# A change to a kernel

A Trainium2 kernel in raw Bass. Each change is traced through the code before it is run; then its result is given, and at the end why.

## The inputs

From the reference program:

~~~python
D_MODEL = 1024
BATCH = 1
SEQ = 256
DEPTH = 2
MOBA_HEAD_DIM = 128
MOBA_HEADS = D_MODEL // (2 * MOBA_HEAD_DIM)
MOBA_BLOCK = 256
MOBA_TOPK = 3
MOBA_QBLOCK = 32
GLA_DV = 128
GLA_HEADS = D_MODEL // (2 * GLA_DV)
GLA_DK = GLA_DV // 2
GLA_GATE_RANK = 16
GLA_GATE_NORM = 16.0
GLA_CHUNK = 64
GDN_DK = 128
GDN_DV = 128
GDN_HEADS = D_MODEL // GDN_DV
GDN_CONV = 4
GDN_CHUNK = 64
RPE_BUCKETS = 32
RPE_MAX_DIST = 2048
N_EXPERTS = 64
TOP_K = 6
N_GROUPS = 8
TOPK_GROUPS = 4
D_EXPERT = 256
D_SHARED = 256
ROUTED_SCALE = 2.5
MOE_BLOCK = 128
DEEPNORM_ALPHA = float((2 * DEPTH) ** 0.25)
DEEPNORM_BETA = float((8 * DEPTH) ** -0.25)
LN_EPS = 1e-5
NORM_EPS = 1e-6
N_EVEN = (DEPTH + 1) // 2
N_ODD = DEPTH // 2
MOBA_W = MOBA_HEADS * MOBA_HEAD_DIM
GLA_QK_W = GLA_HEADS * GLA_DK
GLA_V_W = GLA_HEADS * GLA_DV
EVEN_SPLITS = (MOBA_W, MOBA_W, MOBA_W, GLA_QK_W, GLA_QK_W, GLA_V_W, GLA_V_W, GLA_GATE_RANK)
EVEN_IN = sum(EVEN_SPLITS)
EVEN_MIX = MOBA_W + GLA_V_W
GRID_W = 64
def setup_inputs(seed=0):
    out = dict(first_inputs(seed))
    for name, value in second_inputs(seed + 1).items():
        if name != "x":
            out[name + "_2"] = value
    return out
def setup_inputs(seed=0):
    import zlib
    import numpy as np
    out = dict(_drawn_inputs(seed))
    spreads = {}
    factors = {'rpe_bias': 4.466,
     'ev_gk_w2': 4.68,
     'ev_gk_b': 8.0,
     'ev_norm': 8.0,
     'od_a_log': 3.877,
     'od_dt_bias': 3.18,
     'od_norm': 21.715,
     'ctx_2': 5.701,
     'b_mod_2': 5.454,
     'pool_scale_2': 5.573,
     'q_norm_g_2': 8.0,
     'k_norm_g_2': 8.0,
     'hy_conv_b_2': 8.0,
     'hy_b1_2': 8.0,
     'hy_b2_2': 5.433,
     'hy_freq_2': 8.0}
    for name, (base, spread) in spreads.items():
        noise = np.random.default_rng([zlib.crc32(name.encode()), seed]).standard_normal(out[name].shape)
        drawn = base * np.exp(spread * noise) if base else spread * noise
        out[name] = jnp.asarray(drawn.astype(out[name].dtype))
    for name, factor in factors.items():
        out[name] = (out[name] * factor).astype(out[name].dtype)
    return out
~~~

## The kernel

This version passes the check below. Parts that the changes do not touch are left out, as marked.

~~~python
import math
from contextlib import ExitStack
import numpy as np
import concourse.bass as bass
from concourse import mybir
F32 = mybir.dt.float32
ACT = mybir.ActivationFunctionType
ALU = mybir.AluOpType
AX = mybir.AxisListType
D = 1024
T = 256
NE = 64
ALPHA = float(4 ** 0.25)
FIXED = 4
TURN = "SS" + "QP" * 3 + "P" + "QP" * 6 + "Q"
BLOCKS = []
for kind in TURN:
    at = BLOCKS[-1][0] + BLOCKS[-1][1] if BLOCKS else 0
    BLOCKS.append((at, 4, 32) if kind == "Q" else (at, 2, 64))
NB = len(BLOCKS)
SHARED_AT = 10
LN_EXP = "natural_log_exp_and_others"
def shape_constants():
# ... lines 24 to 33 left out
    key = np.where(np.arange(NE) < FIXED, 1e6 - 1e5 * np.arange(NE), 63.0 - np.arange(NE))
    rank, rows, light = np.zeros(NE), np.zeros(NE), 0
    heavy = FIXED
    for kind, (p0, n, r) in zip(TURN, BLOCKS):
# ... lines 38 to 40 left out
    for kind, (p0, n, r) in zip(TURN, BLOCKS):
# ... lines 42 to 45 left out
    for kind, (p0, n, r) in zip(TURN, BLOCKS):
# ... lines 47 to 57 left out
    for b in (1, 2, 4, 8, 16, 32):
        pair = (p[:, None] // (2 * b)) == (p[None, :] // (2 * b))
# ... lines 60 to 74 left out
    row = (t // 64).astype(np.float32)
# ... lines 76 to 122 left out
    first = ("ident", "flip", "ones", "eps", "incl", "same", "before", "iota", "krow", "rank", "rows", "kcol", "level", "incl2", "after2", "ident2",
             "hot", "rset")
    order = list(first) + [n for n in blk if n not in first]
    at, cols, lo = {}, 0, 0
    for n in order:
        at[n] = (cols, blk[n].shape[1])
        cols += blk[n].shape[1]
        if n == first[-1]:
            lo = cols
# ... lines 132 to 144 left out
class Ticks:
    def __init__(self, events, name):
        self.ev, self.name, self.n, self.now = events, name, {}, None
        events.who.append(self)
    def up(self, kind, *key):
        name = STAGE.get(kind.split("_")[0], kind)
        s = self.ev.sem(f"{name}_{self.name}")
        self.n[name] = self.n.get(name, 0) + 1
        self.now = (s, self.n[name])
        self.ev.table[kind, key] = self.now
        return s, 1
    def also(self, kind, *key):
        self.ev.table[kind, key] = self.now
    def arrive(self, s, *key):
        self.n[s] = self.n.get(s, 0) + 16
        self.ev.table["landed", key] = (self.ev.sem(s), self.n[s])
# ... lines 161 to 168 left out
class Banks:
# ... lines 170 to 173 left out
        self.ids, self.i, self.freed = list(range(8)), 0, {}
    def take(self, key, *freed_by):
        b = self.ids[self.i % len(self.ids)]
        self.i += 1
        before = self.freed.get(b, ())
        self.freed[b] = freed_by
        self.of[key] = b
        return b, before
class Slots:
# ... lines 183 to 186 left out
        self.ids, self.i, self.held = list(range(NS)), 0, {}
    def take(self, key):
        s = self.ids[self.i % len(self.ids)]
        self.i += 1
        before = self.held.get(s)
# ... lines 192 to 195 left out
def build(nc, A, out, at, lo, tab_at):
    ctx = ExitStack()
    with ctx:
        def sb(name, shape, dt=F32):
            return ctx.enter_context(nc.sbuf_tensor(name, shape, dt))
# ... lines 201 to 204 left out
            return sems[name]
        ev = Events(sem)
# ... lines 207 to 213 stand in the diff
        hma = sb("hma", [128, 3, 2048])
        hT = hma[:, 0, :].rearrange("p (a b) -> p a b", b=T)
        misc = hma[:, 1, :]
        acc = hma[:, 2, :].rearrange("p (a b) -> p a b", a=2)
        slab = sb("slab", [128, 9, 2048])
        cs = sb("cs", [128, 3, 8])
        mods = sb("mods", [128, 18, 8])
# ... lines 221 to 226 stand in the diff
        flags = sb("flags", [1, 2], mybir.dt.int32)
        order = sb("order", [1, 2, NE], mybir.dt.int32)
        stat = sb("stat", [128, 4, 16])
        gds = sb("gds", [128, 15, 16])
        nrm = sb("nrm", [128, 2, 12])
        wP = sb("wP", [128, 16, 128])
# ... lines 233 to 235 left out
        def K(name):
            c0, n = at[name]
            return cst[:, c0:c0 + n]
# ... lines 239 to 247 left out
        ident, flip, ones = K("ident"), K("flip"), K("ones")
# ... lines 249 to 263 left out
        def pair(v):
            return v.rearrange("p (m n) -> p m n", m=2)
        def mm(e, o, lhsT, rhs, start, stop, skip=False):
            return e.matmul(o, lhsT, rhs, start=start, stop=stop, skip_group_check=skip)
# ... lines 268 to 270 left out
        def afn(e, o, i, fn, scale=1.0, bias=0.0, acc=None):
            return e.activation(o, i, fn, bias=bias, scale=scale, accum_out=acc)
        def ts(e, o, a, s1, s2, op0, op1=None):
            if s2 is None:
                return e.tensor_scalar(o, a, s1, None, op0)
            return e.tensor_scalar(o, a, s1, s2, op0, op1)
        def bank(*key):
            return ps[banks.of.get(key, 0)]
        def fill_bank(e, key, *freed_by):
            b, before = banks.take(key, *freed_by)
            for x in before:
                e.wait_ge(*on(*x))
            return ps[b]
# ... lines 284 to 290 stand in the diff
            s, before = slots.take(key)
            if before is not None:
                e.wait_ge(*on("used", before))
# ... lines 294 to 297 left out
        def load_out(e, kind, w, order=(0, 1, 2, 3)):
            for q in order:
                load(e, (kind, q), w[q])
        def proj_f(e, key, n, rhs, freed_by, ready=None):
            u = unit(key, 8, n)
            p = fill_bank(e, key, freed_by)
            e.wait_ge(*on("landed", key))
# ... lines 305 to 312 left out
        def proj_t(e, key, n, lhs, freed_by, ready=None):
            u = unit(key, 8, n)
            p = fill_bank(e, key, freed_by)
            e.wait_ge(*on("landed", key))
# ... lines 317 to 323 left out
        YB = (4, 5, 6, 7)
        def Y(j):
            return ps[YB[j // 2]][:, (j % 2) * 256:(j % 2) * 256 + 256]
        def down(e, key, rhs, first, last):
            u = unit(key, 2, 1024)
            e.wait_ge(*on("landed", key))
# ... lines 330 to 335 left out
        def take_y(e, freed_by):
            for b in YB:
                for x in banks.freed.get(b, ()):
                    e.wait_ge(*on(*x))
                banks.freed[b] = (freed_by,)
            banks.ids, banks.i = [0, 1, 2, 3], 0
        def YT(m, f):
            return ps[YB[2 * m + f]][:, :]
        def take_yt(e, kind):
            for b, (m, f) in zip(YB, ((0, 0), (0, 1), (1, 0), (1, 1))):
                for x in banks.freed.get(b, ()):
# ... lines 347 to 352 stand in the diff
                    mm(e, YT(m, f)[:, j * 128:j * 128 + 128], xT[:, 4 * f + j, m * 128:m * 128 + 128], ident, j == 0, False,
                       True)
        def give_y():
            banks.ids, banks.i = [4, 5, 6, 7, 0, 1, 2, 3], 0
        def out_pe(e, kind, src, ready, res, between=None, order=(0, 1, 2, 3)):
            take_y(e, ("y_res", res))
            for i, q in enumerate(order):
# ... lines 360 to 364 left out
        def out_rows_pe(e, kind, src, ready, res, between=None, order=(0, 1, 2, 3)):
# ... lines 366 to 387 left out
        def rows_pe(e, kind, cols, ready=None):
# ... lines 389 to 397 left out
        def rows_act(e, kind, dst, freed_by=()):
            for f in range(2):
# ... lines 400 to 403 left out
                afn(e, dst[f], bank("g_row", kind, f)[:, :], ACT.Copy).then_inc(*C.up("g_rowc", kind, f))
        def scale_dve(e, kind, q, res, rows):
            u = unit((kind, q), 2, 1024)
            e.wait_ge(*on("landed", (kind, q)))
# ... lines 408 to 412 left out
        TASKS = [(r, 0, False) for r in range(12)] + [(12, 1, False), (13, 1, False), (12, 2, True), (13, 2, True),
# ... lines 414 to 421 left out
        def ada_steps(e, tasks):
            for n in tasks:
                c, total = TASKS[n][1], acc[:, n % 2, :]
                for k in range(8):
                    q, i = k // 2, k % 2
                    w = ada_at(n, q)[:, i * 1024:i * 1024 + 1024]
                    if i == 0:
                        e.wait_ge(*on("landed", ("ada", n, q)))
                    if k == 0:
                        if n > 1:
                            e.wait_ge(*on("ada_col", n - 2))
                        t = ts(e, total, w, cs[:, c, 0:1], None, ALU.mult)
                    else:
                        e.wait_ge(*on("ada_sum", n, k - 1))
                        t = e.scalar_tensor_tensor(total, w, cs[:, c, k:k + 1], total, ALU.mult, ALU.add)
                    t.then_inc(*V.up("ada_sum", n, k))
# ... lines 438 to 442 left out
        def ada_pool(e, tasks, first=True):
# ... lines 444 to 452 left out
        def ada_pe(e, n):
            p = fill_bank(e, ("ada_col", n), ("mods", n))
            e.wait_ge(*on("ada_sum", n, 7))
            for k in range(8):
                t = mm(e, p[:, k:k + 1], acc[:, n % 2, k * 128:k * 128 + 128], one_f, True, True, True)
            t.then_inc(*P.up("ada_col", n))
        def ada_dve(e, n):
            r, _, of_ctx = TASKS[n]
            one = 1.0 if r in (1, 4, 7, 10, 13, 16) else 0.0
            dst = modc[:, r - 12, :] if of_ctx else mods[:, r, :]
            e.wait_ge(*on("ada_col", n))
            e.scalar_tensor_tensor(dst, bank("ada_col", n)[:, 0:8], one, modb[:, r, :], ALU.add, ALU.add).then_inc(
# ... lines 465 to 478 left out
        def start_act(e):
            e.wait_ge(*on("landed", "tab_in"))
# ... lines 481 to 487 left out
        def start_dve(e):
# ... lines 489 to 492 left out
            e.wait_ge(*on("landed", "x"))
# ... lines 494 to 505 left out
        def rstd_act(e, kind, src, sq, eps, ready, rs, rs_free, between=None):
# ... lines 507 to 518 left out
        def heads_act(e, kind, x, n, sq, rn, scale, ready, rn_free=None):
# ... lines 520 to 524 left out
        def roots_act(e, kind, n, rn, scale, rn_free=None):
# ... lines 526 to 534 left out
        def heads_pe(e, kind, n, sq, between=None):
            for i in range(n // 2):
                p = fill_bank(e, ("h_sum", kind, i), ("h_ln", kind, i))
                e.wait_ge(*on("h_sq", kind, i))
                mm(e, p[:, :], ones, sq[:, 2 * i:2 * i + 2, :], True, True).then_inc(*P.up("h_sum", kind, i))
# ... lines 540 to 544 left out
        def stats_dve(e, kind, m, about_zero=False, between=None):
# ... lines 546 to 562 left out
        def res_dve(e, kind, vi, l, hbase, hsec, f):
# ... lines 564 to 574 left out
            def centre(m):
# ... lines 576 to 578 left out
                ts(e, n_tok[:, m, 0:512], YT(m, 0), n_mv[:, m, 0:1], n_rstd[:, m, 0:1], ALU.subtract,
                   ALU.mult).then_inc(*V.up("n_n", kind, m, 0))
            def turned(m):
# ... lines 582 to 588 left out
                t.then_inc(*V.up("n_x" if hbase is None else "n_h", kind, m, 0))
# ... lines 590 to 595 left out
        def res_pe(e, kind, last, rows=None):
            if rows is not None:
                rows_pe(e, *rows)
            for m in range(2):
                for f in range(2):
                    p = fill_bank(e, ("n_t", kind, m, f), ("n_x", kind, m, f), ("n_x" if last else "n_h", kind, m, f))
                    e.wait_ge(*on("n_n", kind, m, f))
# ... lines 603 to 607 left out
        def res_act(e, kind, last, rows=None, freed_by=()):
            g0, b0, g1, b1 = (comb[:, i, :] for i in range(4))
            def centre(m):
                e.wait_ge(*on("n_nm", kind, m))
                afn(e, n_tok[:, m, 512:1024], YT(m, 1), ACT.Identity, scale=n_rstd[:, m, 0:1],
                    bias=n_nm[:, m, 0:1]).then_inc(*C.up("n_n", kind, m, 1))
# ... lines 614 to 655 left out
        def even_sp(e):
            for n, i in enumerate(E_ORDER):
                if n == 2:
                    e.dma_start(cst[:, 0:lo], A["consts"][:, 0:lo]).then_inc(*Q.arrive("in", "in"))
                load(e, ("e_proj", i), A["ev_glr"] if i == 12 else A["ev_in"][i])
            load_out(e, "e_out", A["ev_out"], E_OUT)
        def even_pool(e):
            e.wait_ge(*on("e_tabc"))
            e.dma_start(scr.ap(), rs_t[0:4, 0, :]).then_inc(*G.arrive("tab", "tab"))
            e.wait_ge(*on("landed", "tab"))
# ... lines 666 to 802 left out
        def even_act(e):
# ... lines 804 to 811 left out
            def weighed(h):
                e.wait_ge(*on("e_pv", h))
                afn(e, e_mix[:, h, :], bank("e_pv", h)[:, 0:256], ACT.Copy).then_inc(*C.up("e_mx", h))
            def chunk(c):
                e.wait_ge(*on("g_o", c))
                afn(e, g_oT[:, :, c * 64:c * 64 + 64],
                    bank("g_o", c)[:, 0:256].rearrange("p (h i) -> p h i", h=4), ACT.Copy).then_inc(*C.up("g_oT", c))
# ... lines 819 to 825 left out
            e.wait_ge(*on("landed", "in"))
# ... lines 827 to 853 left out
        def even_dve(e):
            def proj(i, dst, rows=128, cols=512, tokens=False):
                e.wait_ge(*on("e_proj", i))
                p = bank("e_proj", i)[0:rows, 0:cols]
                e.tensor_copy(dst, pair(p) if tokens else p).then_inc(*V.up("e_ev", i))
            def softmax(h):
                for q in (2 * h, 2 * h + 1):
                    e.wait_ge(*on("e_sc", q))
                    e.tensor_reduce(stat[:, 0, q:q + 1], bank("e_sc", q)[:, 0:256], AX.X, ALU.max,
                                    negate=True).then_inc(*V.up("e_max", q))
# ... lines 864 to 902 left out
            e.tensor_tensor_scan(flat(gb), K("rset"), flat(gz), 0.0, ALU.mult, ALU.add).then_inc(*V.up("dve"))
# ... lines 904 to 920 left out
            for m in range(2):
                e.wait_ge(*on("g_a", m, 3))
                e.tensor_tensor(g_aT[:, 4 * m:4 * m + 4, :], bank("g_a", m)[:, :].rearrange("p (h i) -> p h i", h=4),
                                bc(K("incl"), 4), ALU.mult).then_inc(*V.up("g_am", m))
# ... lines 925 to 970 left out
        r_sc, r_sel, r_gm = rtm[:, 0, :, :], rtm[:, 1, :, :], rtm[:, 2, :, 0:8]
        r_neg = rtm[:, 4, :, 16:24]
        r_cut = rtm[:, 3:6, :, :].rearrange("p a m e -> p (a m e)")
        r_over, r_past, r_w = rtm[:, 5, :, :], rtm[:, 4, :, :], rtm[:, 0, :, :]
        r_msk = S(6, 2048)[:, 1792:1920].rearrange("p (m e) -> p m e", m=2)
        r_rk = S(6, 2048)[:, 1920:2048].rearrange("p (m e) -> p m e", m=2)
        r_half = S(4, 2048)[0:64, :]
        r_kr, r_gt, r_pi = (r_half[:, 64 * i:64 * i + 64] for i in range(3))
        r_kc, r_rc = r_half[:, 192:193], r_half[:, 193:194]
        r_mT, r_rT, r_t, r_sT = (r_half[:, 256 * i:256 * i + 256] for i in range(1, 5))
        m_sh = S(6, 2048)[:, 768:1280].rearrange("p (a n) -> p a n", a=2)
# ... lines 982 to 985 left out
        m_G = [S(3, 2048)[:, 256 * i:256 * i + 256].rearrange("p (m n) -> p m n", m=2) for i in range(2)]
        m_PW = [S(3, 2048)[:, 512 + 256 * i:768 + 256 * i].rearrange("p (m n) -> p m n", m=2) for i in range(2)]
# ... lines 988 to 991 left out
        def router_dve(e, l):
            s4 = rtS[:, :, 0:64]
            gs = rtG[:, :, 0:8]
            def chain(i):
                i.then_inc(*V.up("dve"))
                e.wait_ge(*V.now)
# ... lines 998 to 1030 left out
                i = e.match_replace(r_cut[:, 80 * m:80 * m + 66], rt8[:, m, 0, :], rtS[:, m, :], -3e38)
            chain(i)
            for m in range(2):
# ... lines 1034 to 1039 stand in the diff
            chain(e.reciprocal(rt8[:, :, 1, 1:2], rt8[:, :, 1, 0:1]))
# ... lines 1041 to 1070 stand in the diff
            e.tensor_tensor(r_past, r_rk, bc(K("rows"), 2), ALU.subtract).then_inc(*V.up("dve"))
            e.wait_ge(*V.now)
            e.tensor_reduce(rt8[:, 0, 2, 0:1], r_past, AX.XY, ALU.max).then_inc(*V.up("m_top", l))
        def over_ranks_dve(e, l):
            def chain(i):
                i.then_inc(*V.up("dve"))
                e.wait_ge(*V.now)
            e.wait_ge(*on("m_topt", l))
            e.tensor_reduce(rt8[0:1, 0, 2, 1:2], bank("m_topt", l)[0:1, 0:128], AX.X, ALU.max).then_inc(
# ... lines 1080 to 1083 left out
            chain(e.tensor_tensor(r_over, r_over, r_w, ALU.mult))
        def by_row(v, q):
            p0, n, rows = BLOCKS[q]
            return v[:, :, p0:p0 + n].unsqueeze(3).broadcast_to([128, 2, n, rows])
        def of_block(v, q):
            return v.rearrange("p m (x r) -> p m x r", r=BLOCKS[q][2])
        def chosen_dve(e, l, q):
            p0, n, rows = BLOCKS[q]
# ... lines 1092 to 1103 stand in the diff
            e.wait_ge(*on("m_G", l, q))
            for kk in range(4):
                k = 4 * half + kk
                for m in range(2):
                    t = mm(e, p[:, kk * 128:kk * 128 + 128], n_tok[:, m, k * 128:k * 128 + 128], m_G[q % 2][:, m, :],
                           m == 0, m == 1)
            t.then_inc(*P.up("m_xg", l, q, half))
        def gather_act(e, l, q):
            e.wait_ge(*on("m_xg", l, q, 0))
            if q == 1:
                e.wait_ge(*on("m_shv", l, 1))
# ... lines 1115 to 1118 left out
        def gather_dve(e, l, q):
            e.wait_ge(*on("m_xg", l, q, 1))
            for k in range(4, 8):
                t = ts(e, m_xl[q % 2][:, k, :], bank("m_xg", l, q, 1)[:, (k - 4) * 128:(k - 4) * 128 + 128],
                       comb[:, 2, k:k + 1], comb[:, 3, k:k + 1], ALU.mult, ALU.add)
            t.then_inc(*V.up("m_xl", l, q, 1))
        def scatter_pe(e, l, q, m):
            for f in range(2):
                e.wait_ge(*on("m_ysc", l, q, f))
                t = mm(e, YT(m, f), m_tp[:, q % 2, 256 + m * 128:384 + m * 128], m_ys[:, q % 2, f * 512:f * 512 + 512],
                       False, q == NB - 1, True)
                if q == NB - 1:
                    t.then_inc(*P.up("y_out", f"m{l}", m, f))
            if m and q < NB - 1:
                t.then_inc(*P.up("m_y", l, q))
            elif m:
                P.also("m_y", l, q)
        def moe_sp(e, l, own, opening):
# ... lines 1137 to 1143 stand in the diff
                if x is not None:
                    slots.held.pop(s, None)
# ... lines 1146 to 1154 left out
            for q, (p0, n, rows) in enumerate(BLOCKS):
# ... lines 1156 to 1160 left out
                if p0 == FIXED:
                    e.wait_ge(*on("m_ord", l))
                rows_of = [bass.ds(0 if ev.dry else v, 128) for v in
                           ([128 * x for x in range(p0, p0 + n)] if p0 < FIXED else
                            [e.value_load(order[0:1, l, x:x + 1], min_val=0, max_val=128 * (NE - 1))
                             for x in range(p0, p0 + n)])]
                for part in (0, 4, "d"):
                    for x in range(n):
                        src = A["moe_d"][l] if part == "d" else A["moe_gu"][l, part // 4]
# ... lines 1170 to 1183 stand in the diff
            mm(e, p[0:64, 128:256], r_msk[:, 1, :], K("before"), False, True)
            for m in range(2):
                t = tr(e, p[0:64, 256 + m * 128:384 + m * 128], r_msk[:, m, :])
            t.then_inc(*P.up("m_rank", l))
        def weights_pe(e, l):
            p = fill_bank(e, ("m_selt", l), ("m_sT", l))
            e.wait_ge(*on("m_selr", l))
# ... lines 1191 to 1206 stand in the diff
            for m in range(2):
                for kk in range(2):
                    t = mm(e, YT(m, j // 4)[:, (j % 4) * 128:(j % 4) * 128 + 128], m_shh[:, kk, m * 128:m * 128 + 128],
# ... lines 1210 to 1215 stand in the diff
            for m in range(2):
                for k in range(8):
                    if k % 4 == 0:
                        e.wait_ge(*on("n_h", h, m, k // 4))
# ... lines 1220 to 1251 stand in the diff
                p = fill_bank(e, ("m_gu", l, q), ("m_hh", l, q))
                e.wait_ge(*on("m_xl", l, q, 0))
                for k in range(8):
# ... lines 1255 to 1257 left out
                    for i, x in enumerate(es):
                        u = unit(("m_w", l, x, k0), 4, 512)
                        if k == k0:
                            e.wait_ge(*on("landed", ("m_w", l, x, k0)))
                        t = mm(e, p[at[i], :], m_xl[q % 2][:, k, at[i]], u[:, k - k0, :], k == 0, k == 7, True)
                        if k % 4 == 3:
# ... lines 1264 to 1269 stand in the diff
                    gather_pe(e, l, q + 1, 0)
                if q == 1:
# ... lines 1272 to 1277 left out
                e.wait_ge(*on("m_PW", l, q))
                for m in range(2):
                    tr(e, p[:, 256 + m * 128:384 + m * 128], m_PW[q % 2][:, m, :])
# ... lines 1281 to 1283 left out
                t.then_inc(*P.up("m_tt", l, q))
                if q:
# ... lines 1286 to 1291 stand in the diff
                    for kk in range(2):
                        for i, x in enumerate(es):
                            key = ("m_w", l, x, "d")
                            u = unit(key, 2, 1024)
                            if half == 0 and kk == 0:
                                e.wait_ge(*on("landed", key))
                            t = mm(e, p[at[i], :], m_tp[:, q % 2, kk * 128 + rows * i:kk * 128 + rows * i + rows],
                                   u[:, kk, half * 512:half * 512 + 512], kk == 0, kk == 1, True)
                            if kk == 1:
                                t.then_inc(*P.up("m_ys", l, q, half, i))
                                if half == 1:
                                    P.also("used", key)
                    P.also("m_ys", l, q, half)
            for m in range(2):
                scatter_pe(e, l, NB - 1, m)
            over(e, l, over_pe, P)
# ... lines 1308 to 1327 stand in the diff
            e.preload_act_table_set(LN_EXP)
        def moe_dve(e, l):
            router_dve(e, l)
            def shared(m):
# ... lines 1332 to 1345 stand in the diff
                    x = m_shd[j % 2]
                    e.wait_ge(*on("landed", ("m_shd", l, j)))
                    e.tensor_tensor(x, x, bc(g_rows[j // 4][:, (j % 4) * 128:(j % 4) * 128 + 128], 2), ALU.mult).then_inc(
                        *V.up("m_shs2", l, j))
                e.wait_ge(*on("m_sg", l, q))
                if q > 1:
# ... lines 1352 to 1360 stand in the diff
                e.wait_ge(*on("m_tt", l, q))
                if q > 1:
                    e.wait_ge(*on("m_y", l, q - 2))
# ... lines 1364 to 1369 stand in the diff
                    e.wait_ge(*on("m_ys", l, q, f))
                    e.tensor_tensor(m_ys[:, q % 2, f * 512:f * 512 + 512], bank("m_ys", l, q, f)[:, :], g_rows[f],
# ... lines 1372 to 1377 left out
        def over(e, l, body, who):
# ... lines 1379 to 1383 left out
            with e.If_ne(flag, 0):
                e.wait_ge(*on("m_y", l, NB - 1))
                e.wait_ge(*on("m_ttc", l, NB - 1))
                e.wait_ge(*on("m_ysc", l, NB - 1, 1))
# ... lines 1388 to 1394 left out
        def over_sp(e, L, l):
            for x in range(NE):
                row = e.value_load(order[0:1, l, x:x + 1], min_val=0, max_val=128 * (NE - 1))
                if x > 1:
                    e.wait_ge(*on(L + "o_y", x - 2))
                for w in range(3):
                    src = A["moe_d"][l] if w == 2 else A["moe_gu"][l, w]
                    e.dma_start(wbuf[:, (x % 2) * 3 + w, :], src[bass.ds(0 if ev.dry else row, 128), :]).then_inc(*Q.arrive(f"{L}o_w{x % 2}", (L, "over", x)))
        def over_pe(e, L, l):
# ... lines 1404 to 1417 left out
            for x in range(NE + 1):
                if x < NE:
# ... lines 1420 to 1423 left out
                    e.wait_ge(*on("landed", (L, "over", x)))
# ... lines 1425 to 1443 left out
        def over_act(e, L, l):
            for x in range(NE):
# ... lines 1446 to 1448 left out
                afn(e, o_wv[:, x % 2, :], ps[3][:, 0:256], ACT.Copy).then_inc(*C.up(L + "o_w", x))
# ... lines 1450 to 1455 left out
        def over_dve(e, L, l):
# ... lines 1457 to 1466 left out
            for x in range(NE):
                e.wait_ge(*on("landed", (L, "over", x)))
# ... lines 1469 to 1513 left out
        def delta_pool(e):
            e.wait_ge(*on("n_n", "m0", 0, 0))
# ... lines 1516 to 1675 left out
        def delta_act(e):
# ... lines 1677 to 1683 left out
            def copy_in(n):
# ... lines 1685 to 1689 left out
                afn(e, raw[:, n % 3, :, 3:259], pair(bank("d_proj", n)[:, :]), ACT.Copy).then_inc(*C.up("d_raw", n))
# ... lines 1691 to 1754 left out
            def chain(i):
                i.then_inc(*V.up("dve"))
                e.wait_ge(*V.now)
# ... lines 1758 to 1912 left out
        def rms_dve(e, kind, src, base, gi, dst, ready, mcols=None, u=None):
# ... lines 1914 to 1923 left out
                e.tensor_tensor(o, src[:, 2 * i:2 * i + 2, :], bc(rs, 2), ALU.mult).then_inc(*V.up("n_n", kind, i))
# ... lines 1925 to 2289 left out
            def chain(t):
                t.then_inc(*V.up("dve"))
                e.wait_ge(*V.now)
# ... lines 2293 to 2303 left out
        def hyena_sp(e):
# ... lines 2305 to 2312 left out
            e.wait_ge(*on("landed", "out", 3))
# ... lines 2314 to 2321 left out
        def filt_pe(e, n):
# ... lines 2323 to 2325 left out
            if n == 0:
                e.wait_ge(*on("y_hd", 1))
                e.wait_ge(*on("landed", "w3"))
# ... lines 2329 to 2334 left out
        def filt_dve(e, n):
# ... lines 2336 to 2339 left out
            e.tensor_tensor(y_f[m][dr][:, o * 768 + hf * 384:o * 768 + hf * 384 + 384], bank("y_filt", n)[:, 0:384],
                            K("dec")[:, m * 768 + hf * 384:m * 768 + hf * 384 + 384], ALU.mult).then_inc(
# ... lines 2342 to 2349 left out
        def hyena_pe(e):
# ... lines 2351 to 2379 left out
            def rows_and_weights():
# ... lines 2381 to 2388 left out
                e.wait_ge(*on("landed", ("y_fn",)))
# ... lines 2390 to 2427 left out
        def hyena_act(e):
# ... lines 2429 to 2442 left out
            for n, (s, i) in enumerate(Y_CONV):
# ... lines 2444 to 2448 left out
                afn(e, raw3[:, n % 2, :, 1:257], pair(bank("y_proj", n)[:, :]), ACT.Copy).then_inc(*C.up("y_pc", n))
            for i in range(3):
                e.wait_ge(*on("y_proj", 9 + i))
                afn(e, y_gt[:, 2 * i:2 * i + 2, :], pair(bank("y_proj", 9 + i)[:, :]), ACT.Silu).then_inc(
# ... lines 2453 to 2457 left out
            for o in range(2):
                for f in range(2):
                    for q in range(2):
                        for c in range(2):
# ... lines 2462 to 2464 left out
                            afn(e, y_Z[f][:, q * 768 + c * 384:q * 768 + c * 384 + 384],
                                bank("y_F", o, f, q, c)[:, 0:384], ACT.Copy, scale=(1.0, -1.0)[q]).then_inc(
# ... lines 2467 to 2473 left out
                if o:
                    for j in range(2):
                        e.wait_ge(*on("y_f2", j))
                        afn(e, y_yt[:, j, :], bank("y_f2", j)[:, 0:256], ACT.Copy, scale=1.0 / 256).then_inc(*C.up("y_yt", j))
# ... lines 2478 to 2490 left out
        def hyena_dve(e):
# ... lines 2492 to 2518 left out
            for o in range(2):
                for j in range(6):
                    e.wait_ge(*on("y_tr", o, j))
                    e.tensor_copy(y_zt[:, :, j * 128:j * 128 + 128], pair(bank("y_tr", o, j)[:, 0:256])).then_inc(
# ... lines 2523 to 2568 left out
        def sp_program(e):
            start_sp(e)
            even_sp(e)
# ... lines 2572 to 2583 stand in the diff
            start_pool(e)
            e.wait_ge(*on("landed", ("ada", 1, 3)))
# ... lines 2586 to 2638 left out
        def _(e):
            sp_program(e)
        @block.gpsimd
        def _(e):
            pool_program(e)
        @block.scalar
        def _(e):
            act_program(e)
        @block.vector
        def _(e):
            dve_program(e)
        @block.tensor
        def _(e):
# ... lines 2652 to 2724 left out
def kernel(**inputs):
    import numpy as _np
# ... lines 2727 to 2733 stand in the diff
    arrays, args = {}, {}
    for name, a in list(packed(inputs).items()) + [("consts", consts), ("table", table)]:
# ... lines 2736 to 2739 left out
    build(nc, args, o, at, lo, tab_at)
    r = _run(nc, [arrays], core_ids=[0])
    return r.results[0]["out_0"].reshape(128, 2, 8, 128).transpose(1, 0, 3, 2).reshape(1, 256, 1024)
~~~

## The check

Each version is built for the chip and then run in the instruction-level simulator with its race detector on. The run must end, and the outputs must be finite and agree with the reference within bounds. A version can fail by a data race, a semaphore race, a deadlock, NaN or inf, wrong values, a read of memory that it has not written, or a refusal by the build. The simulator fills memory that was never written with NaN and refuses most reads of bytes that still belong to an earlier tile.

## Change 1, to the kernel above

~~~diff
--- before.py
+++ after.py
@@ -207,7 +207,7 @@
         P, C, V, G, Q = (Ticks(ev, n) for n in ("pe", "act", "dve", "pool", "sp"))
         on = ev.at
         banks, slots = Banks(), Slots()
-        wbuf = sb("wbuf", [128, 6, 2048])
+        wbuf = sb("wbuf", [128, 7, 2048])
         cst = sb("cst", [128, A["consts"].shape[1]])
         tab = sb("tab", [128, A["table"].shape[1]])
         xT = sb("xT", [128, 8, T])
@@ -221,6 +221,7 @@
         modc = sb("modc", [128, 2, 8])
         rs_t = sb("rs_t", [128, 2, 512])
         comb = sb("comb", [128, 4, 8])
+        r_fx = sb("r_fx", [128, 2, FIXED])[:, :, :]
         rtS = sb("rtS", [128, 2, 66])
         rtG = sb("rtG", [128, 2, 12])
         rt8 = sb("rt8", [128, 2, 8, 8])
@@ -284,7 +285,7 @@
         def place(s):
             return wbuf[:, s, :] if s < 6 else (S(7, 2048), S(8, 2048), flat(wP[:, :, :]), S(1, 2048), S(2, 2048), misc,
                                                 hma[:, 2, :], hma[:, 0, :], cst[:, lo:lo + 2048],
-                                                cst[:, lo + 2048:lo + 4096])[s - 6]
+                                                cst[:, lo + 2048:lo + 4096], wbuf[:, 6, :])[s - 6]
         def unit(key, a, b):
             return place(slots.of.get(key, 0))[:, 0:a * b].rearrange("p (a b) -> p a b", b=b)
         def next_slot(e, key):
@@ -347,6 +348,11 @@
                     e.wait_ge(*on(*x))
                 banks.freed[b] = (("n_n", kind, m, f),)
             banks.ids, banks.i = [0, 1, 2, 3], 0
+        def hold_yt(e, kind):
+            for b, (m, f) in zip(YB, ((0, 0), (0, 1), (1, 0), (1, 1))):
+                for x in banks.freed.get(b, ()):
+                    e.wait_ge(*on(*x))
+                banks.freed[b] = (("n_n", kind, m, f),)
         def add_x_pe(e, parts=((0, 0), (0, 1), (1, 0), (1, 1))):
             for m, f in parts:
                 for j in range(4):
@@ -1034,6 +1040,31 @@
                 i = e.tensor_tensor(r_msk[:, m, :], r_cut[:, 80 * m:80 * m + 64], s4[:, m, :], ALU.not_equal)
             i.then_inc(*V.up("m_msk", l))
             e.wait_ge(*V.now)
+        def order_dve(e, l):
+            def chain(i):
+                i.then_inc(*V.up("dve"))
+                e.wait_ge(*V.now)
+            p = bank("m_cnt", l)
+            e.wait_ge(*on("m_cnt", l))
+            e.scalar_tensor_tensor(r_kr, p[0:64, 0:64], 64.0, K("krow")[0:64, :], ALU.mult, ALU.add)
+            chain(e.scalar_tensor_tensor(r_kc, p[0:64, 64:65], 64.0, K("kcol")[0:64, 0:1], ALU.mult, ALU.add))
+            chain(ts(e, r_gt, r_kr, r_kc, None, ALU.is_gt))
+            chain(e.tensor_reduce(r_rc, r_gt, AX.X, ALU.add))
+            ts(e, r_pi, K("rank")[0:64, :], r_rc, None, ALU.is_equal).then_inc(*V.up("m_pi", l))
+            e.wait_ge(*on("m_fxr", l))
+            p = bank("m_fxr", l)
+            for m in range(2):
+                t = e.scalar_tensor_tensor(r_fx[:, m, :], p[:, 72 + 8 * m:72 + 8 * m + FIXED], 1.0, r_msk[:, m, 0:FIXED],
+                                           ALU.add, ALU.mult)
+            chain(t)
+            chain(ts(e, r_fx, r_fx, -1.0, None, ALU.add))
+            chosen_dve(e, l, 0)
+            e.wait_ge(*on("m_perm0", l))
+            e.tensor_copy(order[0:1, l, :], bank("m_cnt", l)[0:1, 128:192]).then_inc(*V.up("m_ord", l))
+        def weights_dve(e, l):
+            def chain(i):
+                i.then_inc(*V.up("dve"))
+                e.wait_ge(*V.now)
             chain(e.tensor_tensor(r_sel, r_msk, r_sc, ALU.mult))
             chain(e.tensor_reduce(rt8[:, :, 1, 0:1], r_sel, AX.X, ALU.add))
             chain(ts(e, rt8[:, :, 1, 0:1], rt8[:, :, 1, 0:1], 1e-20, None, ALU.add))
@@ -1041,30 +1072,16 @@
             for m in range(2):
                 i = ts(e, r_sel[:, m, :], r_sel[:, m, :], rt8[:, m, 1, 1:2], 2.5, ALU.mult, ALU.mult)
             i.then_inc(*V.up("m_selr", l))
-        def order_dve(e, l):
-            def chain(i):
-                i.then_inc(*V.up("dve"))
-                e.wait_ge(*V.now)
-            p = bank("m_cnt", l)
-            e.wait_ge(*on("m_cnt", l))
-            e.scalar_tensor_tensor(r_kr, p[0:64, 0:64], 64.0, K("krow")[0:64, :], ALU.mult, ALU.add)
-            e.scalar_tensor_tensor(r_kc, p[0:64, 64:65], 64.0, K("kcol")[0:64, 0:1], ALU.mult, ALU.add).then_inc(
-                *V.up("m_key", l))
-            e.wait_ge(*V.now)
-            chain(ts(e, r_gt, r_kr, r_kc, None, ALU.is_gt))
-            chain(e.tensor_reduce(r_rc, r_gt, AX.X, ALU.add))
-            ts(e, r_pi, K("rank")[0:64, :], r_rc, None, ALU.is_equal).then_inc(*V.up("m_pi", l))
+        def ranks_dve(e, l):
             e.wait_ge(*on("m_rank", l))
             e.wait_ge(*on("m_mT", l))
-            chain(e.tensor_tensor(r_t, bank("m_rank", l)[0:64, 0:256], r_mT, ALU.mult))
+            e.tensor_tensor(r_t, bank("m_rank", l)[0:64, 0:256], r_mT, ALU.mult).then_inc(*V.up("dve"))
+            e.wait_ge(*V.now)
             e.scalar_tensor_tensor(r_rT, r_mT, -1.0, r_t, ALU.add, ALU.add).then_inc(*V.up("m_rT", l))
         def tables_dve(e, l):
             p = bank("m_perm", l)
             e.wait_ge(*on("m_perm", l))
-            e.tensor_copy(r_rk, pair(p[:, 0:128])).then_inc(*V.up("dve"))
-            e.wait_ge(*V.now)
-            chosen_dve(e, l, 0)
-            e.tensor_copy(order[0:1, l, :], p[0:1, 256:320]).then_inc(*V.up("m_ord", l))
+            e.tensor_copy(r_rk, pair(p[:, 0:128]))
             e.tensor_copy(r_w, pair(p[:, 128:256])).then_inc(*V.up("m_tab", l))
             e.wait_ge(*V.now)
         def past_dve(e, l):
@@ -1092,12 +1109,13 @@
             if q > 1:
                 e.wait_ge(*on("m_xg", l, q - 2, 1))
             row = K("iota")[:, 0:rows].unsqueeze(1).unsqueeze(1).broadcast_to([128, 2, n, rows])
-            e.tensor_tensor(of_block(m_G[q % 2], q), row, by_row(r_rk, q), ALU.is_equal).then_inc(*V.up("m_G", l, q))
+            e.tensor_tensor(of_block(m_G[q % 2], q), row, by_row(r_fx if p0 < FIXED else r_rk, q), ALU.is_equal).then_inc(*V.up("m_G", l, q))
         def shares_dve(e, l, q):
             if q > 1:
                 e.wait_ge(*on("m_tt", l, q - 2))
             e.wait_ge(*on("m_G", l, q))
-            e.tensor_tensor(of_block(m_PW[q % 2], q), of_block(m_G[q % 2], q), by_row(r_w, q), ALU.mult).then_inc(
+            w = r_sel if BLOCKS[q][0] < FIXED else r_w
+            e.tensor_tensor(of_block(m_PW[q % 2], q), of_block(m_G[q % 2], q), by_row(w, q), ALU.mult).then_inc(
                 *V.up("m_PW", l, q))
         def gather_pe(e, l, q, half):
             p = fill_bank(e, ("m_xg", l, q, half), ("m_xl", l, q, half))
@@ -1137,7 +1155,8 @@
             out_of = [slots.ids[(slots.i + i) % NS] for i in range(NS)]
             opening = [(out_of[s[1]] if isinstance(s, tuple) else s, x) for s, x in opening]
             begin = [s for s, _ in own] + [s for s, _ in opening]
-            cycle = [s for s, _ in own] + [13] + [s for s, _ in opening]
+            first, last = [s for s, _ in opening[0:4]], [s for s, _ in opening[4:]]
+            cycle = [own[0][0], own[1][0]] + first + [own[2][0], 13] + last
             slots.ids, slots.i = begin + cycle * 14, 0
             opens = dict([*own, *opening, (13, ("m_sh", l, 1, 1))])
             for s, x in opens.items():
@@ -1170,14 +1189,24 @@
                         fill(("m_w", l, p0 + x, part), src[rows_of[x], :])
             slots.ids, slots.i = list(range(NS)), 0
             over(e, l, over_sp, Q)
-        def ranks_pe(e, l):
-            p = fill_bank(e, ("m_cnt", l), ("m_key", l))
+        def counts_pe(e, l):
+            p = fill_bank(e, ("m_cnt", l), ("m_ord", l))
             e.wait_ge(*on("m_msk", l))
             for m in range(2):
                 mm(e, p[0:64, 0:64], ones[:, 0:64], r_msk[:, m, :], m == 0, m == 1)
             for m in range(2):
                 t = mm(e, p[0:64, 64:65], r_msk[:, m, :], ones[:, 0:1], m == 0, m == 1)
             t.then_inc(*P.up("m_cnt", l))
+            banks.ids, banks.i = [0, 1, 2, 3], 0
+            p = fill_bank(e, ("m_fxr", l), ("m_G", l, 0))
+            mm(e, p[:, 72:72 + FIXED], K("before"), r_msk[:, 0, 0:FIXED], True, True, True)
+            mm(e, p[:, 80:80 + FIXED], ones, r_msk[:, 0, 0:FIXED], True, False, True)
+            mm(e, p[:, 80:80 + FIXED], K("before"), r_msk[:, 1, 0:FIXED], False, True, True).then_inc(*P.up("m_fxr", l))
+        def order_pe(e, l):
+            e.wait_ge(*on("m_pi", l))
+            mm(e, bank("m_cnt", l)[0:1, 128:192], K("kcol")[0:64, 1:2], r_pi, True, True, True).then_inc(
+                *P.up("m_perm0", l))
+        def ranks_pe(e, l):
             p = fill_bank(e, ("m_rank", l), ("m_rT", l))
             mm(e, p[0:64, 0:128], r_msk[:, 0, :], K("before"), True, True)
             mm(e, p[0:64, 128:256], r_msk[:, 0, :], ones, True, False)
@@ -1191,16 +1220,15 @@
             for m in range(2):
                 t = tr(e, p[0:64, m * 128:m * 128 + 128], r_sel[:, m, :])
             t.then_inc(*P.up("m_selt", l))
-        def order_pe(e, l):
+        def tables_pe(e, l):
             p = fill_bank(e, ("m_perm", l), ("m_tab", l))
-            e.wait_ge(*on("m_pi", l))
             e.wait_ge(*on("m_rT", l))
             e.wait_ge(*on("m_sT", l))
             for m in range(2):
                 mm(e, p[:, m * 64:m * 64 + 64], r_rT[:, m * 128:m * 128 + 128], r_pi, True, True)
             for m in range(2):
-                mm(e, p[:, 128 + m * 64:192 + m * 64], r_sT[:, m * 128:m * 128 + 128], r_pi, True, True)
-            mm(e, p[0:1, 256:320], K("kcol")[0:64, 1:2], r_pi, True, True).then_inc(*P.up("m_perm", l))
+                t = mm(e, p[:, 128 + m * 64:192 + m * 64], r_sT[:, m * 128:m * 128 + 128], r_pi, True, True)
+            t.then_inc(*P.up("m_perm", l))
         def shared_pe(e, l, j):
             e.wait_ge(*on("m_shv", l, 1))
             e.wait_ge(*on("m_shs2", l, j))
@@ -1210,6 +1238,7 @@
                            m_shd[j % 2][:, kk, :], False, False, True)
             t.then_inc(*P.up("m_shy", l, j))
         def moe_pe(e, l, h):
+            banks.ids, banks.i = [5, 6, 7, 4], 0
             p = fill_bank(e, ("m_log", l), ("m_exp", l))
             u = unit(("m_rt", l), 8, 64)
             e.wait_ge(*on("landed", ("m_rt", l)))
@@ -1220,32 +1249,27 @@
                     t = mm(e, p[:, m * 64:m * 64 + 64], hT[:, k, m * 128:(m + 1) * 128], u[:, k, :], k == 0, k == 7)
             t.then_inc(*P.up("m_log", l))
             P.also("used", ("m_rt", l))
-            def shared(m, half):
+            def shared(m, half, ks=range(8)):
                 key = (("m_shg", l), ("m_shu", l))[half]
                 u = unit(key, 8, 256)
-                e.wait_ge(*on("landed", key))
-                for k in range(8):
+                if ks[0] == 0:
+                    e.wait_ge(*on("landed", key))
+                for k in ks:
                     t = mm(e, bank("m_sh", l, m)[:, half * 256:half * 256 + 256], u[:, k, m * 128:m * 128 + 128],
                            hT[:, k, :], k == 0, k == 7)
-                t.then_inc(*P.up("m_sh", l, m, half))
-                if m == 1:
-                    P.also("used", key)
-            fill_bank(e, ("m_sh", l, 0), ("m_shv", l, 0))
-            shared(0, 0)
-            shared(0, 1)
-            ranks_pe(e, l)
-            fill_bank(e, ("m_sh", l, 1), ("m_shv", l, 1))
-            shared(1, 0)
-            weights_pe(e, l)
+                if ks[-1] == 7:
+                    t.then_inc(*P.up("m_sh", l, m, half))
+                    if m == 1:
+                        P.also("used", key)
+            for m in range(2):
+                fill_bank(e, ("m_sh", l, m), ("m_shv", l, m))
+                shared(m, 0)
+            shared(0, 1, range(4))
+            counts_pe(e, l)
+            shared(0, 1, range(4, 8))
             order_pe(e, l)
-            shared(1, 1)
-            take_yt(e, f"m{l}")
-            for m in range(2):
-                for f in range(2):
-                    e.wait_ge(*on("n_x", h, m, f))
-            gather_pe(e, l, 0, 0)
-            add_x_pe(e)
-            gather_pe(e, l, 0, 1)
+            for half in range(2):
+                gather_pe(e, l, 0, half)
             for q, (p0, n, rows) in enumerate(BLOCKS):
                 es = range(p0, p0 + n)
                 at = [slice(rows * i, rows * i + rows) for i in range(n)]
@@ -1264,6 +1288,10 @@
                             t.then_inc(*P.up("m_gu", l, q, k0, i))
                             P.also("used", ("m_w", l, x, k0))
                 P.also("m_gu", l, q, 1)
+                if q == 0:
+                    shared(1, 1)
+                    ranks_pe(e, l)
+                    weights_pe(e, l)
                 if q:
                     scatter_pe(e, l, q - 1, 0)
                 if q + 1 < NB:
@@ -1286,6 +1314,13 @@
                     scatter_pe(e, l, q - 1, 1)
                 if q + 1 < NB:
                     gather_pe(e, l, q + 1, 1)
+                if q == 0:
+                    tables_pe(e, l)
+                    hold_yt(e, f"m{l}")
+                    for m in range(2):
+                        for f in range(2):
+                            e.wait_ge(*on("n_x", h, m, f))
+                    add_x_pe(e)
                 for half in range(2):
                     p = fill_bank(e, ("m_ys", l, q, half), ("m_ysc", l, q, half))
                     e.wait_ge(*on("m_ttc", l, q))
@@ -1308,20 +1343,22 @@
         def moe_act(e, l):
             e.wait_ge(*on("m_log", l))
             afn(e, r_sc, pair(bank("m_log", l)[:, 0:128]), ACT.Exp, scale=-1.0).then_inc(*C.up("m_exp", l))
-            for m in range(2):
-                if m:
-                    e.wait_ge(*on("m_rank", l))
-                    afn(e, r_mT, bank("m_rank", l)[0:64, 256:512], ACT.Copy).then_inc(*C.up("m_mT", l))
-                    e.wait_ge(*on("m_selt", l))
-                    afn(e, r_sT, bank("m_selt", l)[0:64, 0:256], ACT.Copy).then_inc(*C.up("m_sT", l))
+            def shared(m):
                 e.wait_ge(*on("m_sh", l, m, 1))
                 afn(e, m_sh[:, m, :], bank("m_sh", l, m)[:, 0:256], ACT.Silu).then_inc(*C.up("m_shs", l, m))
+            shared(0)
             gather_act(e, l, 0)
             for q in range(NB):
                 e.wait_ge(*on("m_gu", l, q, 1))
                 if q > 1:
                     e.wait_ge(*on("m_hh", l, q - 2))
                 afn(e, m_sg[:, q % 2, :], bank("m_gu", l, q)[:, 0:256], ACT.Silu).then_inc(*C.up("m_sg", l, q))
+                if q == 0:
+                    shared(1)
+                    e.wait_ge(*on("m_rank", l))
+                    afn(e, r_mT, bank("m_rank", l)[0:64, 256:512], ACT.Copy).then_inc(*C.up("m_mT", l))
+                    e.wait_ge(*on("m_selt", l))
+                    afn(e, r_sT, bank("m_selt", l)[0:64, 0:256], ACT.Copy).then_inc(*C.up("m_sT", l))
                 if q + 1 < NB:
                     gather_act(e, l, q + 1)
             over(e, l, over_act, C)
@@ -1332,14 +1369,13 @@
                 e.wait_ge(*on("m_shs", l, m))
                 e.tensor_tensor(m_shh[:, m, :], bank("m_sh", l, m)[:, 256:512], m_sh[:, m, :], ALU.mult).then_inc(
                     *V.up("m_shv", l, m))
+            order_dve(e, l)
+            weights_dve(e, l)
             shared(0)
-            order_dve(e, l)
-            tables_dve(e, l)
+            gather_dve(e, l, 0)
+            e.wait_ge(*on("m_selr", l))
             shares_dve(e, l, 0)
             chosen_dve(e, l, 1)
-            shared(1)
-            gather_dve(e, l, 0)
-            past_dve(e, l)
             for q in range(NB):
                 if 0 <= q - SHARED_AT < 8:
                     j = q - SHARED_AT
@@ -1352,9 +1388,12 @@
                     e.wait_ge(*on("m_tt", l, q - 2))
                 e.tensor_tensor(m_hh[:, q % 2, :], bank("m_gu", l, q)[:, 256:512], m_sg[:, q % 2, :],
                                 ALU.mult).then_inc(*V.up("m_hh", l, q))
+                if q == 0:
+                    shared(1)
+                    ranks_dve(e, l)
                 if q == 1:
                     over_ranks_dve(e, l)
-                if q + 2 < NB:
+                if 0 < q < NB - 2:
                     chosen_dve(e, l, q + 2)
                 if q + 1 < NB:
                     shares_dve(e, l, q + 1)
@@ -1364,6 +1403,10 @@
                 e.tensor_copy(m_tp[:, q % 2, :], bank("m_tt", l, q)[:, :]).then_inc(*V.up("m_ttc", l, q))
                 if q + 1 < NB:
                     gather_dve(e, l, q + 1)
+                if q == 0:
+                    tables_dve(e, l)
+                    chosen_dve(e, l, 2)
+                    past_dve(e, l)
                 for f in range(2):
                     if q == 0:
                         e.wait_ge(*on("g_rowc", f"m{l}", f))
@@ -2572,12 +2615,12 @@
             moe_sp(e, 0, ((15, ("g_mix", 1)), (10, ("g_mix", 1)), (14, ("g_mix", 1))),
                    ((6, ("e_sc", 7)), (9, ("e_mx", 3)), (7, ("g_mix", 1)), (("out", 0), None), (("out", 1), None),
                     (4, ("ada_sum", 7, 7)), (5, ("ada_sum", 7, 7)), (8, ("ada_sum", 7, 7)), (11, ("ada_sum", 7, 7)),
-                    (("out", 2), None), (("out", 3), None), (12, ("ada_col", 7))))
+                    (("out", 2), None), (("out", 3), None), (12, ("ada_col", 7)), (16, ("e_sc", 7))))
             delta_sp(e)
             moe_sp(e, 1, ((15, None), (11, ("d_acc", 11)), (14, None)),
                    ((6, ("d_va", 3, 1)), (10, ("d_va", 3, 1)), (9, ("d_o", 3)), (7, ("d_mix", 3)), (8, ("d_mix", 3)),
                     (("out", 0), None), (("out", 1), None), (4, ("ada_sum", 15, 7)), (5, ("ada_sum", 15, 7)),
-                    (("out", 2), None), (("out", 3), None), (12, ("ada_col", 15))))
+                    (("out", 2), None), (("out", 3), None), (12, ("ada_col", 15)), (16, ("ada_sum", 15, 7))))
             attn_sp(e)
             hyena_sp(e)
         def pool_program(e):
@@ -2727,7 +2770,7 @@
     import concourse.bacc as _bacc
     from concourse import mybir as _mybir
     from concourse.bass_utils import run_bass_kernel_spmd as _run
-    nc = _bacc.Bacc("TRN2", target_bir_lowering=False, num_devices=1)
+    nc = _bacc.Bacc("TRN2", target_bir_lowering=False, num_devices=1, dynamic_dma_scratch_size=8192)
     consts, at, lo = shape_constants()
     inputs = {name: _np.asarray(a) for name, a in inputs.items()}
     table, tab_at = small_table(inputs)
~~~

### Trace

1. Hunks in order.
- `wbuf` grows from 6 to 7 slots of 2048 fp32 (+8 KiB per partition); `r_fx` [128,2,4] is new.
- `place`: slot 16 maps to `wbuf[:, 6, :]`.
- `hold_yt`: `take_yt` without the reset of `banks.ids`.
- The router tail moves to `weights_dve`. `order_dve` now builds `r_fx`, calls `chosen_dve(0)` and copies `order` from bank `m_cnt`; `m_key` is gone.
- `ranks_dve` is split off; `tables_dve` loses `chosen_dve` and the `order` copy.
- `chosen_dve` and `shares_dve` read `r_fx` and `r_sel` for the fixed blocks.
- `moe_sp`: `cycle` reordered.
- `counts_pe` (banks `m_cnt`, `m_fxr`), a new `order_pe`, and `tables_pe`.
- `moe_pe`: banks [5,6,7,4] first, `shared(0,1)` split into k 0..3 and 4..7, rank, weight and table work moved into q == 0.
- `moe_act` and `moe_dve` reordered to match; both openings gain slot 16; DMA scratch set to 8192.

2. Space. `wbuf` adds 8192 bytes and `r_fx` 32 bytes, while the scratch drops from 16 KiB to 8 KiB. The total cannot be formed, since `cst` and `tab` sizes are left out. `NS` is left out too; `cycle * 14` uses all of `own`, 13 and `opening`, so slot 16 enters through the printed lines.

3. Banks by hand. From [5,6,7,4]: `m_log` 5, `m_sh` 0 on 6, `m_sh` 1 on 7, `m_cnt` 4. From [0,1,2,3]: `m_fxr` 0, `m_xg`(0,0) 1, `m_xg`(0,1) 2, `m_gu` 0 on 3, `m_rank` 0, `m_selt` 1, `m_xg`(1,0) 2, `m_tt` 0 on 3, `m_xg`(1,1) 0, `m_perm` 1, `m_ys`(0,0) 2, `m_ys`(0,1) 3. Does any release lie behind its own waiter? `m_rank` waits `m_G` 0, raised in `order_dve`. `m_xg`(1,1) waits `m_rT`, raised by `ranks_dve` at q == 0 after `m_hh` 0. `m_perm` waits `m_sT`, which ScalarE raises after `shared(1)`. `hold_yt` waits `m_ord`, `m_exp`, `m_shv` 0 and `m_shv` 1, all raised before VectorE waits on `m_ys`. VectorE reaches `tables_dve` after `gather_dve(1)`, needing only `m_xg`(1,1) and `m_perm`. No cycle appears among these lines.

4. Bank 0 under two keys of work. Groups at columns 72:76 and 80:84 run one after the other, the second opening after the first has closed. `m_G` 0 follows both VectorE reads of the bank through `chain(t)`, so the refill by `m_rank` is ordered.

5. Bank 4. `order_pe` writes `[0:1, 128:192]` after `wait_ge(on("m_pi"))`; the reads for `r_kr` and `r_kc` end in a `chain` before `m_pi`. The copy into `order` waits `m_perm0`. That bank is serialised in both directions.

6. Bank 6 and the split group. The sequence on bank 6 is: `shared(0,0)` into 0:256 (start at k 0, stop at k 7), then `shared(0,1, range(4))` into 256:512 with start at k 0. Between its halves TensorE writes banks 4 and 0 only. The Trainium skill, "PSUM — Partial Sum Buffer", says a first matmul clears written-bits only in the bank that holds its output, so k 4..7 still accumulate. ScalarE reads bank 6 after `m_sh`(0,1), which follows k 7. Bank 7 gets its second half at q == 0 and is read only after `m_sh`(1,1).

7. `r_fx` values. For m 0, `before.T @ r_msk[:,0,0:4]` counts earlier tokens; for m 1 the full count of m 0 is added. `(p + 1) * msk - 1` gives the rank or -1. The old path is `msk * p + msk - 1`, which is identical. The operand orientation matches `ranks_pe`, where `K("before")` is contracted over its partition axis as well. Fixed experts carry keys 1e6 down to 7e5, against at most 64·256 + 63 for the others, so they hold positions 0..3 and `r_sel[:, :, p0:p0+n]` equals `r_w` there. Blocks 0 and 1 have p0 0 and 2, both below `FIXED`.

8. VectorE neighbours. `shares_dve(0)` reads `r_sel` after `wait_ge(on("m_selr"))`. `weights_dve` reads `r_msk` behind the `V.now` wait closing `router_dve`. `r_w` aliases `r_sc`; its write in `tables_dve` comes after the read in `weights_dve`, which is closed by a `chain`. `chosen_dve(2)` and `past_dve` read `r_rk` after the `m_tab` wait. `chosen_dve(2)` overwrites `m_G[0]` after `m_xg`(0,1) and after waits on `V.now` that cover `shares_dve(0)`. `chosen_dve(1)` writes `m_G[1]` and reads `r_fx`, already chained.

9. ScalarE. `gather_act(1)` waits `m_shv` 1; VectorE raises it after `m_shs` 1, which ScalarE issues earlier in the same trip. `m_shh` is read by `shared_pe` from q 10 on. `r_mT` and `r_sT` are written before `ranks_dve` and `tables_pe` wait on them. Bank 0 sees ScalarE's `m_mT` copy first, then VectorE after `wait_ge(on("m_mT"))`.

10. Removed waits. `take_yt` and the `n_x` waits stood before `gather_pe(0,0)`. The gather reads `n_tok` and `m_G`; `n_tok` is covered because `m_log` waited `n_h` for every m and f, which follow `n_n`. `add_x_pe` keeps the `n_x` waits and precedes the first `scatter_pe` at q == 1. `m_log` takes bank 5 through `fill_bank`, which waits the `n_n` release recorded for it.

11. Slots. `hT` is slot 13 (`hma[:, 0, :]`), opened by `m_sh`(1,1), now raised after `m_gu` 0. It is absent from `begin` (16 entries) and sixth-plus in `cycle` (index 7), so its load is the 24th. Block 0 needs 6 expert loads plus the router and shared ones, all inside `begin` if `fill` draws in order; `m_gu` 0 needs no load queued behind slot 13. The sync engine waits `m_ord` at block 2; `m_ord` depends on `m_perm0`, which precedes any expert weight. Slot 16 is fresh memory in layer 0, opened on `e_sc` 7 or `ada_sum` 15, and later reuse within a layer goes through `held`. `over_sp` touches only `wbuf` slots 0..5. The body of `fill` and lines 1146 to 1160 are left out.

12. `past_dve` moves to the end of q == 0; `m_top` is consumed on TensorE under `if q == 1`, and `over_ranks_dve` waits `m_topt` at q == 1 after `m_hh` 1. TensorE reaches that point after `scatter_pe` has waited `m_ysc` 0, by which time VectorE has passed `past_dve`, so the chain is open.

13. Weighing. No printed line shows a race, a cycle or a wrong value. The riskiest new access is the TensorE write into bank 4 by `order_pe` between two VectorE uses, closed by `e.wait_ge(*on("m_pi", l))` and `e.wait_ge(*on("m_perm0", l))`. Residual risks, in order: SBUF space at build, the smaller descriptor scratch, and the slot order in omitted lines. The forecast is that the version passes.

Verdict before the run: it passes the check (chance of passing: 66 in 100).

### Result

The version passed the check.

## Why change 1 passed

A near version failed with a data race:

~~~text
PsumBankConflict: PSUM bank conflict (core 0): DVE READ(ps0) and the earlier PE WRITE(ps0) both use PSUM bank 0, partitions 0-31, and nothing orders them: the earlier instruction is PE instruction #484 and engine DVE is only synchronized with PE instructions through #481.
Prior Instruction I-14242 :  PE Matmult out=[dt.float32@ps0_set+80:[[512, 128], [1, 4]]] in=[dt.float32@slab_set+14144:[[18432, 128], [1, 4]], dt.float32@cst_set+644:[[8646, 128], [1, 128]]] start_tensor_calc=False stop_tensor_calc=True tile_size=(128, 128) tile_position=(0, 0)  update:S[m_fxr_pe]++1
[cut]
~~~

From that version to this one:

~~~diff
--- before.py
+++ after.py
@@ -1053,4 +1053,5 @@
             ts(e, r_pi, K("rank")[0:64, :], r_rc, None, ALU.is_equal).then_inc(*V.up("m_pi", l))
             e.wait_ge(*on("m_fxr", l))
+            p = bank("m_fxr", l)
             for m in range(2):
                 t = e.scalar_tensor_tensor(r_fx[:, m, :], p[:, 72 + 8 * m:72 + 8 * m + FIXED], 1.0, r_msk[:, m, 0:FIXED],
@@ -1060,5 +1061,5 @@
             chosen_dve(e, l, 0)
             e.wait_ge(*on("m_perm0", l))
-            e.tensor_copy(order[0:1, l, :], p[0:1, 128:192]).then_inc(*V.up("m_ord", l))
+            e.tensor_copy(order[0:1, l, :], bank("m_cnt", l)[0:1, 128:192]).then_inc(*V.up("m_ord", l))
         def weights_dve(e, l):
             def chain(i):
@@ -1197,4 +1198,6 @@
                 t = mm(e, p[0:64, 64:65], r_msk[:, m, :], ones[:, 0:1], m == 0, m == 1)
             t.then_inc(*P.up("m_cnt", l))
+            banks.ids, banks.i = [0, 1, 2, 3], 0
+            p = fill_bank(e, ("m_fxr", l), ("m_G", l, 0))
             mm(e, p[:, 72:72 + FIXED], K("before"), r_msk[:, 0, 0:FIXED], True, True, True)
             mm(e, p[:, 80:80 + FIXED], ones, r_msk[:, 0, 0:FIXED], True, False, True)
@@ -1236,4 +1239,5 @@
             t.then_inc(*P.up("m_shy", l, j))
         def moe_pe(e, l, h):
+            banks.ids, banks.i = [5, 6, 7, 4], 0
             p = fill_bank(e, ("m_log", l), ("m_exp", l))
             u = unit(("m_rt", l), 8, 64)
@@ -1263,5 +1267,4 @@
             shared(0, 1, range(4))
             counts_pe(e, l)
-            banks.ids, banks.i = [0, 1, 2, 3], 0
             shared(0, 1, range(4, 8))
             order_pe(e, l)
~~~

The tightest place is the fixed-expert rank matmuls into `p[:, 72:72 + FIXED]` and `p[:, 80:80 + FIXED]`. In the near version they stayed in the `m_cnt` bank and were issued after `P.up("m_cnt", l)`. `order_dve` waits only `on("m_cnt", l)` before reading `p[0:64, 0:64]` and `p[0:64, 64:65]` for `r_kr` and `r_kc`, so nothing orders those reads and the three later matmuls. The message fits: VectorE is synchronized through #481, while #484, I-14242, writes `ps0_set+80` and raises `m_fxr_pe`. The reader is cut off; it is likely the `r_kr` read.

The columns are disjoint, but the rule from the Trainium skill, "PSUM — Partial Sum Buffer", is that two engines on one bank and quadrant collide whatever the addresses. The message applies the same rule to partitions 0-31.

This version closes it with `p = fill_bank(e, ("m_fxr", l), ("m_G", l, 0))`: `m_cnt` is the fourth take from `[5, 6, 7, 4]`, bank 4, and `m_fxr` the first from `[0, 1, 2, 3]`, bank 0. `p = bank("m_fxr", l)` is read only after `e.wait_ge(*on("m_fxr", l))`, and the `order` copy names `bank("m_cnt", l)`, behind `m_perm0`. The simulator pass settles nothing about the chip.

The trace in hindsight. Steps 3 to 5 decided it: `m_cnt` on bank 4, `m_fxr` on bank 0, accesses ordered. The trace never named that split as the guard and ranked `order_pe` riskiest.

Step 6 is sound: "between its halves TensorE writes banks 4 and 0 only" holds. Step 3 is incomplete: its "needing only `m_xg`(1,1) and `m_perm`" omits the `m_tt` wait that VectorE passes earlier in that trip.

Steps 2, 10, 11 and 12 rested on left-out lines (`NS`, `res_dve`, `fill`, the `q == 1` body); step 3's `m_tt` bank did too. The result settles space at build and shows no slot deadlock in this run; the 8192 scratch on the chip is not run.

To carry over. When matmuls are added after the increment that a PSUM bank's reader waits on, check whether they write that same bank and quadrant; disjoint columns do not separate them, while another bank or quadrant, or a wait that orders the two accesses, does.
